# A change to a kernel

A Trainium2 kernel in raw Bass. Each change is traced through the code before it is run; then its result is given, and at the end why.

## The inputs

From the reference program:

~~~python
D_MODEL = 1024
BATCH = 1
SEQ = 512
DEPTH = 1
HEAD_DIM = 64
DIL_CONFIGS = ((128, 1), (512, 4), (2048, 16))
N_DIL_GROUPS = 3
DIL_HEADS = 4
DIL_WIDTH = DIL_HEADS * HEAD_DIM
MOBA_HEADS = 8
MOBA_WIDTH = MOBA_HEADS * HEAD_DIM
MOBA_BLOCK = 256
MOBA_TOPK = 3
MOBA_QCHUNK = 16
RMS_EPS = 1e-6
NEG_INF = -1e30
SPLIT_SIZES = (N_DIL_GROUPS * 3 * DIL_WIDTH, DIL_WIDTH, 3 * MOBA_WIDTH, MOBA_WIDTH, D_MODEL, D_MODEL)
IN_COLS = N_DIL_GROUPS * 3 * DIL_WIDTH + DIL_WIDTH + 4 * MOBA_WIDTH + 2 * D_MODEL
kernel_name = 'hybrid_dilated_moba_gated'
_drawn_inputs = setup_inputs
def setup_inputs(seed: int = 0) -> dict:
    key = jax.random.key(seed)
    ks = jax.random.split(key, 8)
    x = jax.random.normal(ks[0], (BATCH, SEQ, D_MODEL), jnp.float32)
    norm_g = 1.0 + 0.05 * jax.random.normal(ks[1], (DEPTH, D_MODEL), jnp.float32)
    w_in = jax.random.normal(ks[2], (DEPTH, D_MODEL, IN_COLS), jnp.float32) * D_MODEL ** -0.5
    b_merge = 0.1 * jax.random.normal(ks[3], (DEPTH, 2 * D_MODEL), jnp.float32)
    w_pa = jax.random.normal(ks[4], (DEPTH, DIL_WIDTH, D_MODEL), jnp.float32) * DIL_WIDTH ** -0.5
    w_pb = jax.random.normal(ks[5], (DEPTH, MOBA_WIDTH, D_MODEL), jnp.float32) * MOBA_WIDTH ** -0.5
    w_out = jax.random.normal(ks[6], (DEPTH, D_MODEL, D_MODEL), jnp.float32) * D_MODEL ** -0.5
    final_g = 1.0 + 0.05 * jax.random.normal(ks[7], (D_MODEL,), jnp.float32)
    return {'x': x, 'norm_g': norm_g, 'w_in': w_in, 'b_merge': b_merge,
            'w_pa': w_pa, 'w_pb': w_pb, 'w_out': w_out, 'final_g': final_g}
def setup_inputs(seed=0):
    import zlib
    import numpy as np
    out = dict(_drawn_inputs(seed))
    spreads = {}
    factors = {'norm_g': 3.942, 'b_merge': 8.0}
    for name, (base, spread) in spreads.items():
        noise = np.random.default_rng([zlib.crc32(name.encode()), seed]).standard_normal(out[name].shape)
        drawn = base * np.exp(spread * noise) if base else spread * noise
        out[name] = jnp.asarray(drawn.astype(out[name].dtype))
    for name, factor in factors.items():
        out[name] = (out[name] * factor).astype(out[name].dtype)
    return out
~~~

## The kernel

This version passes the check below. Parts that the changes do not touch are left out, as marked.

~~~python
from contextlib import ExitStack
import concourse.bass as bass
from concourse import mybir
import numpy as np
F32 = mybir.dt.float32
F32R = mybir.dt.float32r
I32 = mybir.dt.int32
ALU = mybir.AluOpType
ACT = mybir.ActivationFunctionType
AX = mybir.AxisListType
P = 128
SEQ = 512
D = 1024
TT = SEQ // P
KT_D = D // P
HD = 64
HU = 4
UW = HU * HD
EPS = 1e-6
BIG = 1e32
# ... lines 21 to 26 stand in the diff
DIL = [1, 4, 16]
C_A = NDIL * 3 * UW
# ... lines 29 to 37 left out
for u, kind in enumerate(UNITS):
# ... lines 39 to 50 left out
OPS = []
for kind, c in PARTS:
# ... lines 53 to 58 left out
for part in PARTS:
# ... lines 60 to 64 left out
for kind, c in LOADS[len(CHUNKS):]:
# ... lines 66 to 72 left out
for m in reversed(range(len(SPLITS))):
# ... lines 74 to 76 left out
    elif item[1] < 2:
# ... lines 78 to 80 left out
assert all(DUE[a] <= DUE[b] for a, b in zip(SPLITS, SPLITS[1:]))
def first_due(q):
# ... lines 83 to 89 stand in the diff
NWS = len(W_PLACES)
NWB = 5
# ... lines 92 to 94 left out
NRAW = 3
# ... lines 96 to 102 left out
LOAD_OF = {item: n for n, item in enumerate(LOADS)}
def step_kind(n):
    return CHUNKS[n // 2][0]
# ... lines 106 to 113 left out
def pbank(n):
    return n % 2
# ... lines 116 to 122 left out
    return sum(1 for m in range(n) if in_residues(m))
def taken_count(n):
    return sum(1 for m in range(n + 1)
               if m % 2 == n % 2 and not stacks(m) and not in_residues(m))
# ... lines 127 to 145 left out
    for i, (at, n) in enumerate(prow(kind)):
# ... lines 147 to 152 left out
    T_KEYS.append((sum(n for _, n in T_KEYS), max(SEQ - P * _kt, 256)))
# ... lines 154 to 169 left out
HEADS = []
# ... lines 171 to 173 left out
    x.n, x.unit, x.kind = h, h // HU, UNITS[h // HU]
    x.local, x.pair, x.part = h % HU, (h % HU) // 2, HD * (h % 2)
    x.fills, x.rows, x.blocks, x.minima = fills(x.kind), prow(x.kind), blocks(x.kind), minima(x.kind)
    x.s0, x.m0, x.t0 = _s, _m, _t
# ... lines 178 to 184 left out
assert TURN_BANK.index(2) % 2 == 0
# ... lines 186 to 188 left out
    return 6 * (h // HU + 1) + h % HU
# ... lines 190 to 201 stand in the diff
def gated_in(slot):
    return [n for n, g in enumerate(GATED) if g[0] == slot]
# ... lines 204 to 209 stand in the diff
        def sb(name, shape, dt, stack=top):
            return stack.enter_context(nc.sbuf_tensor(name, shape, dt))
        def sem(name):
            return top.enter_context(nc.semaphore(name))
        raw = sb("raw", [P, NRAW, KT_D * 256], F32)
        wstack = ExitStack()
# ... lines 216 to 224 left out
        o_dil = sb("o_dil", [P, NDIL, TT, UW], F32, ostack)
        with ExitStack() as stack:
            V_odd = sb("V_odd", [P, TT, UW], F32, stack)
# ... lines 228 to 240 left out
        ident = sb("ident", [P, P], F32)
# ... lines 242 to 265 left out
        astack = ExitStack()
# ... lines 267 to 269 left out
        with ExitStack() as stack:
            V_even = sb("V_even", [P, TT, UW], F32, stack)
            with ExitStack() as inner:
                fold_one = sb("fold_one", [P, 4, 256], F32, inner)
            ws_fifth = sb("ws_fifth", [P, 2, 512], F32R, stack)
        V_split_even = sb("V_split_even", [P, TT, HU, 2, HD], F32R, astack)
# ... lines 276 to 282 stand in the diff
            third_full = sb("third_full", [P, 512], F32, stack)
            third_parts = sb("third_parts", [P, 2, 512], F32R, stack)
        pT_hi = sb("pT_hi", [P, T_WIDE], F32R, astack)
        pT_lo = sb("pT_lo", [P, T_WIDE], F32R, astack)
        o_lows = sb("o_lows", [HD, SEQ], F32, astack)
        o_full = sb("o_full", [P, 4, SEQ], F32, astack)
        zf = sb("zf", [P, 6, SEQ], F32, astack)
        dil_T = sb("dil_T", [P, 2, SEQ], F32, astack)
# ... lines 291 to 293 left out
        gdif = sb("gdif", [P, NDIL * TT, NDIL, HU], F32, astack)
        gexp = sb("gexp", [P, NDIL * TT, NDIL, HU], F32, astack)
        gsum = sb("gsum", [P, NDIL * TT, NDIL, HU], F32, astack)
        gtot = sb("gtot", [P, NDIL * TT, HU], F32, astack)
        grec = sb("grec", [P, NDIL * TT, HU], F32, astack)
        coef = sb("coef", [P, NDIL * TT, HU], F32, astack)
        fmin = sb("fmin", [P, 2 * HU, TT], F32, astack)
        fsum = sb("fsum", [P, 2 * HU, TT], F32, astack)
# ... lines 302 to 308 stand in the diff
        t_two = sb("t_two", [P, 4, 2, 512], F32R)
        with ExitStack() as stack:
            gate_first = sb("gate_first", [P, 4, SEQ], F32, stack)
        merged_first = sb("merged_first", [P, 4, SEQ], F32R)
# ... lines 313 to 321 left out
        ps = top.enter_context(nc.psum_tensor("ps", [P, 8, 512], F32))
        def ybank(d):
            return TB if d == ND - 1 else SB
        SB, TB, PVB, MB = 2, 4, 6, 7
        TURN_BANKS = [TB, TB + 1, MB]
# ... lines 327 to 354 left out
        folds_out = [sem(f"folds_out{i}") for i in range(4)]
        wq_in = [sem(f"wq_in{i}") for i in range(2)]
        ws_ready = sem("ws_ready")
        ws_hi = sem("ws_hi")
# ... lines 359 to 364 stand in the diff
        third_out = [sem(f"third_out{i}") for i in range(2)]
# ... lines 366 to 391 left out
        folded_hi = sem("folded_hi")
        folded_lo = sem("folded_lo")
# ... lines 394 to 405 left out
        proj_taken = [sem(f"proj_taken{b}") for b in range(2)]
# ... lines 407 to 412 left out
        misc_taken = sem("misc_taken")
# ... lines 414 to 417 left out
        turned = sem("turned")
        turn_taken = [sem(f"turn_taken{b}") for b in range(3)]
        valued = sem("valued")
        v_split_hi = sem("v_split_hi")
        turned_hi = sem("turned_hi")
        frec_ready = sem("frec_ready")
        normed = sem("normed")
        o_lows_ready = sem("o_lows_ready")
        values_taken = sem("values_taken")
# ... lines 427 to 432 left out
        gexp_ready = sem("gexp_ready")
        coef_ready = sem("coef_ready")
        o_scaled = sem("o_scaled")
# ... lines 436 to 497 left out
        def fold_full(n):
            return fold_two[:, :, :] if n % 2 else fold_one[:, :, :]
# ... lines 500 to 551 left out
        def residue_order(kind, t):
            return t if kind in (BAND, FULL) else t.rearrange("p (i r) -> p r i", r=TT)
        def residue_major(kind, t):
            return t if kind in (BAND, FULL) else t.rearrange("p (r i) -> p r i", r=TT)
        def nmin(h, i, n=1):
            if h.unit < NDIL:
                return stats[:, i:i + n, 8 * h.unit + h.local]
            return fmin[:, h.n - NDIL * HU, i:i + n]
        def row_sum(h, i):
# ... lines 561 to 570 stand in the diff
        def halves(e):
            return slice(HD * e, HD * e + HD), slice(HD - HD * e, 2 * HD - HD * e)
        def before_in_place(n):
            last = HEADS[HU * (n // 6 - 1) + 2 * (n % 2) + 1]
            return last.s0 + len(last.fills)
        def turn_taken_wait(eng, fill):
            b = TURN_BANK[fill]
            eng.wait_ge(turn_taken[b], bank_turns(b, fill + 1))
# ... lines 579 to 589 left out
        def _(sp):
            for i in range(TT):
                sp.dma_start(xs[:, i, :], x_t[:, i, :]).then_inc(x_in[i], 16)
            def place_values(u):
                V = V_odd if u % 2 else V_even
# ... lines 595 to 604 left out
                    heads = KTs[:, 2 * j + e, :, :].bitcast(F32)
                    sp.dma_start(heads[other, :, :], heads[same, :, :]).then_inc(k_copied[j], 16)
# ... lines 607 to 613 stand in the diff
                    sp.wait_ge(folds_out[k], 16)
                else:
# ... lines 616 to 621 stand in the diff
            def load_fold(m):
                sp.dma_start(folded[:, m, :, :, :].rearrange("p e k c -> p (e k c)").bitcast(F32),
                             folds_dram[:, m, :]).then_inc(folds_in[m], 16)
            for n, (k, c) in enumerate(LOADS):
# ... lines 626 to 636 left out
                slot, s = raw[:, n % NRAW, :], raw_in[n % NRAW]
# ... lines 638 to 646 left out
                elif k == "y":
                    at = P * c
                    dst = slot[:, 0:6 * P].rearrange("p (k c) -> p k c", k=6)
                    sp.dma_start(dst[:, 0:2, :], w_pa_t[:, :, at:at + P]).then_inc(s, 16)
                    sp.dma_start(dst[:, 2:6, :], w_pb_t[:, :, at:at + P]).then_inc(s, 16)
                else:
                    dst = slot.rearrange("p (k c) -> p k c", k=KT_D)
                    if n == 0:
                        at = CHUNKS[c][1]
                        sp.dma_start(dst[:, :, 0:P], w_in_t[:, :, at:at + P]).then_inc(first_half_in[0], 16)
                        sp.dma_start(dst[:, :, P:256], w_in_t[:, :, at + P:at + 256]).then_inc(first_half_in[1], 16)
# ... lines 658 to 669 stand in the diff
                    sp.wait_ge(scored, _s)
                    for m in (1, 0, 2):
                        load_fold(m)
                if (k, c) == ("r", 0):
                    sp.wait_ge(valued, NH)
                    load_fold(3)
            sp.wait_ge(masked, _s)
            sp.dma_start(fg[:, :], final_g.partition_broadcast(P)).then_inc(fg_in, 16)
# ... lines 678 to 696 left out
        def _(pool):
# ... lines 698 to 728 left out
            link(nc.gpsimd.affine_select(out=d_quad[:], in_=d_quad[:], compare_op=ALU.is_ge, fill=BIG, base=0,
# ... lines 730 to 735 stand in the diff
            pool.wait_ge(first_half_in[0], 16)
            nc.gpsimd.tensor_copy(hi[:, low_k, :], src[:, low_k, :]).then_inc(first_hi, 1)
            pool.wait_ge(first_hi, 1)
            nc.gpsimd.tensor_tensor(lo[:, low_k, :], src[:, low_k, :], hi[:, low_k, :].bitcast(F32),
                                    ALU.subtract).then_inc(first_lo, 1)
            nc.gpsimd.tensor_copy(hi[:, high_k, :], src[:, high_k, :]).then_inc(hi_ready, 1)
            pool.wait_ge(hi_ready, 1)
            nc.gpsimd.tensor_tensor(lo[:, high_k, :], src[:, high_k, :], hi[:, high_k, :].bitcast(F32),
                                    ALU.subtract).then_inc(lo_ready, 1)
            pool.wait_ge(first_half_in[1], 16)
            src, kt = raw_half(1)
            nc.gpsimd.tensor_copy(ring(w_hi, 1, kt), src).then_inc(hi_ready, 1)
            def normalise(h):
                pool.wait_ge(frec_ready, h.n - NDIL * HU + 1)
                for i, (at, n) in enumerate(h.rows):
                    row = probs[:, h.n % 2, at:at + n]
                    nc.gpsimd.tensor_tensor(row, row, frec[:, h.n - NDIL * HU, i:i + 1].broadcast_to([P, n]),
# ... lines 753 to 758 stand in the diff
                nc.gpsimd.tensor_tensor(o, o, c.unsqueeze(2).broadcast_to([P, TT * HU, HD]),
# ... lines 760 to 766 stand in the diff
                if item[0] == "wo":
                    k = item[1]
                    nc.gpsimd.tensor_tensor(wo("lo", k), raw_out(k), wo("hi", k).bitcast(F32),
                                            ALU.subtract).then_inc(lo_ready, 1)
# ... lines 771 to 773 left out
                nc.gpsimd.tensor_tensor(slot_of(w_lo, o), op_source(item), slot_of(w_hi, o).bitcast(F32),
                                        ALU.subtract).then_inc(lo_ready, 1)
            def third_sum(k):
                pool.wait_ge(wq_in[k % 2], 16 * (k // 2 + 1))
# ... lines 778 to 784 stand in the diff
                pool.wait_ge(third_hi, k + 1)
                hi, lo = (third_place(k)[:, e, :] for e in range(2))
                nc.gpsimd.tensor_tensor(lo, third_full[:, :], hi.bitcast(F32), ALU.subtract).then_inc(third_lo, 1)
            def add_to(dst, src, done):
                nc.gpsimd.tensor_tensor(dst, dst, src, ALU.add).then_inc(done, 1)
            def weigh(i, e, done):
                cols = res(i)[:, 512 * e:512 * e + 512]
                nc.gpsimd.tensor_tensor(cols, cols, fg[:, 512 * e:512 * e + 512], ALU.mult).then_inc(done, 1)
# ... lines 793 to 836 left out
        def _(pe):
# ... lines 838 to 867 left out
            def step_pieces(n):
# ... lines 869 to 891 left out
                def value_rows(i, ks):
                    t = 2 * (n % 2) + i
                    for k in ks:
# ... lines 895 to 899 left out
                        last = pe.matmul(o, hh, wl, start=False, stop=(k == KT_D - 1))
                    if i == 1 and ks[-1] == KT_D - 1:
                        last.then_inc(projected, 1)
# ... lines 903 to 906 left out
                first = pieces[0]
# ... lines 908 to 922 stand in the diff
                if f == 0:
                    pe.wait_ge(k_copied[h.pair], 32 * (h.unit + 1))
                    pe.wait_ge(stacked, q_stacks_before(q_step) + h.local % 2 + 1)
# ... lines 926 to 928 left out
                for i, at, k0, nk in h.fills[f][2]:
                    rows = slice(P * i, P * i + P)
                    if h.kind in RESIDUE:
                        last = pe.matmul(bank[:, at:at + 2 * nk].rearrange("p (a c) -> p a c", a=2),
# ... lines 933 to 958 left out
            def values(h):
# ... lines 960 to 965 left out
                else:
                    for j in range(2):
                        proj_taken_wait(pe, unit_step(h.unit, "v", j))
                if h.kind == FULL:
                    if h.n == NDIL * HU:
                        pe.wait_ge(zeros_ready, 2)
                    for kt, (at, n) in enumerate(T_KEYS):
                        for t in (pT_hi, pT_lo):
                            last = pe.matmul(ps[:, PVB, SEQ - n:SEQ],
                                             split_values(h.unit)[:, kt, h.local, :, :].rearrange("p a c -> p (a c)"),
                                             t[:, at:at + n], start=(kt == 0 and t is pT_hi),
# ... lines 977 to 982 stand in the diff
                    for b, kt in mine:
                        last = pe.matmul(ps[:, PVB, HD * i:HD * i + HD], probsT[:, P * b:P * b + P],
                                         V[:, kt, HD * h.local:HD * h.local + HD],
                                         start=((b, kt) == mine[0]), stop=((b, kt) == mine[-1]))
                last.then_inc(valued, 1)
            for s in range(NS):
                score, turn = [], []
                if s in SCORES:
                    h = HEADS[SCORES[s]]
                    score = [lambda h=h, f=f: scores(h, f) for f in range(len(h.fills))]
                if s in TURNS:
# ... lines 994 to 1000 stand in the diff
                if score:
# ... lines 1002 to 1004 left out
                for i, piece in enumerate(pieces):
# ... lines 1006 to 1011 left out
            def product(o):
                _, q, p = OPS[o]
# ... lines 1014 to 1118 left out
        def _(act):
# ... lines 1120 to 1128 left out
            def split_high(item):
# ... lines 1130 to 1132 left out
                if item[0] == "wo":
# ... lines 1134 to 1141 left out
                    nc.scalar.copy(wo("hi", m), raw_out(m)).then_inc(hi_ready, 1)
# ... lines 1143 to 1145 left out
                o = OP_OF[item]
                slot_free_wait(act, o)
# ... lines 1148 to 1159 stand in the diff
                nc.scalar.copy(ws_place(j)[:, 0, :], ps[:, MB, :]).then_inc(ws_hi, 1)
            def ws_store(j):
                act.wait_ge(ws_lo, j + 1)
                act.dma_start(wsums_dram[:, W_KEPT[j % 3], j // 3, :, :].rearrange("p e c -> p (e c)"),
                              ws_place(j).rearrange("p e c -> p (e c)").bitcast(F32)
                              ).then_inc(ws_out[j % NWB], 16)
            def third_high(k):
                act.wait_ge(third_ready, k + 1)
                if k > 1:
# ... lines 1169 to 1174 stand in the diff
                act.dma_start(wsums_dram[:, 2, k, :, :].rearrange("p e c -> p (e c)"),
                              third_place(k).rearrange("p e c -> p (e c)").bitcast(F32)
                              ).then_inc(third_out[k % 2], 16)
# ... lines 1178 to 1219 left out
            def take_step(n):
# ... lines 1221 to 1223 left out
                if kind in ("k", "q", "v"):
# ... lines 1225 to 1227 left out
                    if kind in "kq":
                        for e in range(2):
                            same, _ = halves(e)
                            dst = KTs[same, 2 * j + e, 0, :] if kind == "k" else QTs[same, 2 * j + e, :]
                            nc.scalar.activation(residue_major(UNITS[u], dst), residue_order(UNITS[u], src[same, :]),
# ... lines 1233 to 1246 stand in the diff
                                           src).then_inc(v_rows_ready, 1)
                elif kind == "z":
                    act.wait_ge(projected, n + 1)
                    nc.scalar.activation(zf[:, n - NZ0, :], src, ACT.Tanh, scale=0.5).then_inc(z_tanh, 1)
                elif kind in ("ra", "rb"):
                    act.wait_ge(projected, n + 1)
                    b = kind == "rb"
                    act.wait_ge(turned, _t)
                    nc.scalar.activation(gate(b, 0, j), src, ACT.Tanh, scale=0.5,
                                         bias=hbias[:, 8 * b + j:8 * b + j + 1]).then_inc(proj_taken[pbank(n)], 1)
            def take_turns(h):
                for f in range(h.tfills):
                    if h.kind == FULL:
                        act.wait_ge(turned, h.t0 + f + 1)
                        act.wait_ge(valued, h.n)
# ... lines 1262 to 1264 left out
                        src, dst = ps[:, TURN_BANKS[f], 0:n], turned_columns(pT_hi, f)
# ... lines 1266 to 1271 stand in the diff
                            act.wait_ge(valued, h.n)
                        n = P * len(h.blocks[4 * f:4 * f + 4])
                        nc.scalar.copy(probsT[:, 512 * f:512 * f + n],
                                       ps[:, TB, 0:n]).then_inc(turn_taken[0], 1)
            def exps(h, between):
                for i, (at, n) in enumerate(h.rows):
# ... lines 1278 to 1282 left out
                    if i == 1:
# ... lines 1284 to 1292 stand in the diff
                act.wait_ge(exp_ready, TT * HU * (g + 1))
                cols = slice(8 * g, 8 * g + 8)
                act.dma_start(by_position(g)[:, :, cols], stats[:, :, cols]).then_inc(stats_out, 16)
            def load_stats():
                act.wait_ge(stats_out, 16 * NDIL)
                for g in range(NDIL):
                    dst = stats3[:, TT * g:TT * g + TT, :, :].rearrange("p n g c -> p n (g c)")
                    act.dma_start(dst, by_position(g)).then_inc(stats_in, 16)
# ... lines 1301 to 1315 left out
            for s in range(NS):
# ... lines 1317 to 1338 left out
                for n in gated_in(s - 2):
                    _, w, c = GATED[n]
                    if n == 0:
                        act.wait_ge(misc_ready, len(MISC))
                    if w == "a":
                        act.wait_ge(dil_gated, c + 1)
                    else:
# ... lines 1346 to 1352 stand in the diff
                    take_o_lows(HEADS[VALUES[s]])
                if s in TURNS:
                    take_turns(HEADS[TURNS[s]])
                if s == COEF - 1:
# ... lines 1357 to 1427 left out
        def _(dve):
# ... lines 1429 to 1470 left out
            def stack_parts(n):
                unit = UNITS[n // 6]
                for e in range(2):
# ... lines 1474 to 1476 left out
                    if step_kind(n) == "q":
                        hi, lo = (residue_major(unit, QTs[rows, 2 * (n % 2) + e, :]) for rows in (same, other))
                        nc.vector.scalar_tensor_tensor(out=lo, in0=src, scalar=HD ** -0.5,
                                                       in1=hi.bitcast(F32), op0=ALU.mult,
                                                       op1=ALU.subtract).then_inc(stacked, 1)
                    else:
                        hi, lo = (residue_major(unit, KTs[same, 2 * (n % 2) + e, part, :]) for part in range(2))
                        nc.vector.tensor_tensor(lo, src, hi.bitcast(F32), ALU.subtract).then_inc(k_low, 1)
            def take_step(n):
# ... lines 1486 to 1492 stand in the diff
                                            hi.bitcast(F32), ALU.subtract).then_inc(proj_taken[pbank(n)], 1)
                elif kind == "z":
                    z = zf[:, n - NZ0, :]
# ... lines 1496 to 1512 stand in the diff
            def gate_moba(c):
                dve.wait_ge(values_taken, NDIL * HU + 2 * c + 2)
                proj_taken_wait(dve, NZ0 + 2 + c)
                z = zf[:, 2 + c, :]
                nc.vector.tensor_tensor(z, o_full[:, c, :], z, ALU.mult).then_inc(moba_gated, 1)
# ... lines 1518 to 1521 left out
            def gated_lows(n):
                _, w, c = GATED[n]
                t = c if w == "a" else 2 + c
                dve.wait_ge(gated_hi, n + 1)
                nc.vector.tensor_tensor(gat_lo[:, t, :], zf[:, t, :], gat_hi[:, t, :].bitcast(F32),
                                        ALU.subtract).then_inc(gated_lo, 1)
# ... lines 1528 to 1534 stand in the diff
                            src = src.rearrange("p (a c) -> p a c", a=2)
# ... lines 1536 to 1541 stand in the diff
                            dve.wait_ge(valued, h.n)
                        n = P * len(h.blocks[4 * f:4 * f + 4])
                        nc.vector.tensor_copy(probsT[:, 512 * f:512 * f + n],
                                              ps[:, TB + 1, 0:n]).then_inc(turn_taken[1], 1)
            def mask_fill(h, f):
                lo, hi, _ = h.fills[f]
                dve.wait_ge(scored, h.s0 + f + 1)
                if h.n >= 2 and f == 0:
                    last = HEADS[h.n - 2]
                    dve.wait_ge(turned, last.t0 + last.tfills)
                at = pfill(h.kind, f)
                dst = probs[:, h.n % 2, at + lo:at + hi]
                if h.kind in RESIDUE:
                    dist = (d_quad if h.kind == QUAD else d_hex)[:, :].unsqueeze(1).broadcast_to([P, 2, P])
                    dst = dst.rearrange("p (i c) -> p i c", i=2)
# ... lines 1557 to 1574 left out
            def softmax_in(h, between):
                k = 0
                for f in range(len(h.fills)):
                    mask_fill(h, f)
                    if f == min(1, len(h.fills) - 1):
                        between()
                    while k < len(h.minima) and h.minima[k][2] < f:
                        min_rows(h, k)
                        k += 1
                while k < len(h.minima):
# ... lines 1585 to 1597 stand in the diff
                dve.wait_ge(stats_in, 16 * NDIL)
                m = [stats3[:, :, g, 0:HU] for g in range(NDIL)]
                link(nc.vector.tensor_tensor(gmin[:], m[0], m[1], ALU.min))
                link(nc.vector.tensor_tensor(gmin[:], gmin[:], m[2], ALU.min))
                nc.vector.tensor_tensor(gdif[:], gmin[:].unsqueeze(2).broadcast_to([P, NDIL * TT, NDIL, HU]),
                                        stats3[:, :, :, 0:HU], ALU.subtract).then_inc(gdif_ready, 1)
            def coef_end():
                dve.wait_ge(gexp_ready, 1)
                link(nc.vector.tensor_tensor(gsum[:], gexp[:], stats3[:, :, :, HU:2 * HU], ALU.mult))
                link(nc.vector.tensor_tensor(gtot[:], gsum[:, :, 0, :], gsum[:, :, 1, :], ALU.add))
                link(nc.vector.tensor_tensor(gtot[:], gtot[:], gsum[:, :, 2, :], ALU.add))
# ... lines 1609 to 1616 stand in the diff
                dve.wait_ge(consumed, OP_OF[("y", d, 1)] + 1)
                if c == 0:
# ... lines 1619 to 1629 left out
                nc.vector.tensor_tensor(merged_part("lo", d), ps[:, ybank(d), :], merged_part("hi", d).bitcast(F32),
                                        ALU.subtract).then_inc(mrg_lo_ready, 1)
# ... lines 1632 to 1677 left out
            def fold(n):
# ... lines 1679 to 1693 left out
                elif n == 2:
                    dve.wait_ge(folded_lo, 1)
                    add(hi[0], hi[2], ALU.subtract, 1)
                    add(out, lo[0], ALU.add, 2)
                    add(out, lo[2], ALU.subtract, 3)
                else:
                    dve.wait_ge(folded_lo, 2)
# ... lines 1701 to 1707 stand in the diff
                _, q, p = OPS[o]
# ... lines 1709 to 1788 left out
                nc.vector.tensor_tensor(ms_part(n, "lo", c), ms_bank(n, c), ms_part(n, "hi", c).bitcast(F32),
                                        ALU.subtract).then_inc(ms_lo, 1)
# ... lines 1791 to 1795 left out
            for s in range(NS):
# ... lines 1797 to 1800 left out
                for n in gated_in(s - 1):
                    _, w, c = GATED[n]
                    (gate_dilated if w == "a" else gate_moba)(c)
# ... lines 1804 to 1813 stand in the diff
                    coef_end()
                if s in VALUES:
                    take_values(HEADS[VALUES[s]])
                if s in SCORES and HEADS[SCORES[s]].kind == FULL:
                    recips(HEADS[SCORES[s]])
# ... lines 1819 to 1947 left out
~~~

## The check

Each version is built for the chip and then run in the instruction-level simulator with its race detector on. The run must end, and the outputs must be finite and agree with the reference within bounds. A version can fail by a data race, a semaphore race, a deadlock, NaN or inf, wrong values, a read of memory that it has not written, or a refusal by the build. The simulator fills memory that was never written with NaN and refuses most reads of bytes that still belong to an earlier tile.

## Change 1, to the kernel above

~~~diff
--- before.py
+++ after.py
@@ -21,6 +21,7 @@
 BAND, QUAD, HEX, FULL = range(4)
 UNITS = [BAND, QUAD, HEX, FULL, FULL]
 RESIDUE = (QUAD, HEX)
+SPLIT = (BAND, FULL)
 NU = len(UNITS)
 NH = NU * HU
 NDIL = 3
@@ -83,7 +84,9 @@
     return OP_OF[("r", q, 0)] - AHEAD
 FOLD_SLOTS = [2, 3, 4, 10]
 FOLD_COUNT = [0, 3, 5, 8, 10]
-FOLD_STORES = [7, 8, 9, 9]
+FOLD_STORES = [6, 7, 8, 9]
+EARLY_AT = [0, 1, 2, 2]
+COEF_LOAD = 18
 W_PLACES = [(12, 1), (13, 1), (14, 1), (15, 1), (16, 0), (16, 1), (17, 1), (18, 1), (19, 1), (20, 1), (21, 1), (22, 0)]
 W_END = (22, 1)
 W_KEPT = [0, 1, 3]
@@ -190,12 +193,10 @@
 SCORES = {scores_slot(h): h for h in range(NH)}
 TURNS = {scores_slot(h) + 1: h for h in range(NH)}
 VALUES = {scores_slot(h) + 2: h for h in range(NH)}
-MISC = []
 COEF = scores_slot(NDIL * HU - 1) + 2
 COEF_END = COEF + 5
-SCALED = [COEF + 6, COEF + 6, COEF + 7]
-NTURN = 2
-MISC += [(COEF + 7 + 2 * g + c, (c, g)) for g in range(NTURN) for c in range(2)]
+SCALED = [COEF + 8, COEF + 6, COEF + 7]
+MISC = [(COEF_END + 1, "coef")] + [(COEF + 9 + c, c) for c in range(2)]
 LAST_MISC = scores_slot(NH - 1) + 2
 GATED = [(LAST_MISC, "a", 0), (LAST_MISC, "b", 0), (LAST_MISC, "b", 1),
          (LAST_MISC + 1, "a", 1), (LAST_MISC + 1, "b", 2), (LAST_MISC + 1, "b", 3)]
@@ -204,6 +205,7 @@
 def hybrid_layer_program(nc, x, norm_g, w_in, b_merge, w_pa, w_pb, w_out, final_g, out):
     stats_dram = nc.dram_tensor("stats_by_position", (SEQ, NDIL * 8), F32, kind="Internal").ap()
     folds_dram = nc.dram_tensor("folds", (P, 4, 2048), F32, kind="Internal").ap()
+    coef_dram = nc.dram_tensor("coef_by_head", (2, 2, SEQ), F32, kind="Internal").ap()
     wsums_dram = nc.dram_tensor("output_weight_sums", (P, 4, 4, 2, 512), F32, kind="Internal").ap()
     top = ExitStack()
     with top:
@@ -276,7 +278,10 @@
         with ExitStack() as stack:
             probsT = sb("probsT", [P, 7 * P], F32, stack)
             early = ExitStack()
-            folded_early = sb("folded_early", [P, 4, 2, 4, 256], F32R, early)
+            folded_early = sb("folded_early", [P, 3, 2, 4, 256], F32R, early)
+            band_hi = sb("band_hi", [P, 8 * P], F32R, early)
+            band_lo = sb("band_lo", [P, 8 * P], F32R, early)
+            band_lows = sb("band_lows", [HD, SEQ], F32, early)
             early.close()
             wq_raw = sb("wq_raw", [P, 2, 2, D], F32, stack)
             ws_parts = sb("ws_parts", [P, 3, 2, 512], F32R, stack)
@@ -302,7 +307,9 @@
         frec = sb("frec", [P, 2 * HU, TT], F32, astack)
         with ExitStack() as stack:
             V_rows = sb("V_rows", [P, TT, UW], F32, stack)
-        third_again = sb("third_again", [P, 2, 512], F32R, astack)
+        with ExitStack() as stack:
+            third_again = sb("third_again", [P, 2, 512], F32R, stack)
+        coef_rows = sb("coef_rows", [P, 2, SEQ], F32, astack)
         astack.close()
         hstack.close()
         t_three = sb("t_three", [P, 4, 2, 512], F32R)
@@ -359,6 +366,9 @@
         ws_lo = sem("ws_lo")
         ws_out = [sem(f"ws_out{i}") for i in range(NWB)]
         zeros_ready = sem("zeros_ready")
+        band_zeros = sem("band_zeros")
+        coef_out = sem("coef_out")
+        coef_in = sem("coef_in")
         third_ready = sem("third_ready")
         third_hi = sem("third_hi")
         third_lo = sem("third_lo")
@@ -561,10 +571,18 @@
             if h.unit < NDIL:
                 return stats[:, i, 8 * h.unit + HU + h.local:8 * h.unit + HU + h.local + 1]
             return fsum[:, h.n - NDIL * HU, i:i + 1]
+        BAND_PIECES = [[(0, 512, 0)], [(0, 256, 512), (256, P, 896)]]
+        BAND_HIGHS = 3 * HU
+        def band_out(c):
+            return o_dil[:, BAND, :, :].rearrange("p t c -> p (t c)")[:, SEQ * c:SEQ * c + SEQ]
+        def coef_turned():
+            return gdif[0:TT * HU, :, :, :].rearrange("p n g h -> p (n g h)")[:, 0:P]
+        def lows_count(h):
+            return h.n + 1 if h.kind == BAND else h.n - NDIL * HU + HU + 1
         def split_values(u):
             return V_split_odd if u % 2 else V_split_even
         def v_steps_before(n):
-            return sum(1 for m in range(n) if step_kind(m) == "v" and UNITS[m // 6] == FULL)
+            return sum(1 for m in range(n) if step_kind(m) == "v" and UNITS[m // 6] in SPLIT)
         def turned_columns(t, f):
             t = t[:, T_FILL * f:T_FILL * f + T_FILL]
             return t if f < 2 else t.rearrange("p (a b c) -> p a b c", a=2, b=2)[:, :, 0, :]
@@ -607,7 +625,7 @@
             def store_fold(m):
                 sp.wait_ge(folded_lo, m + 1)
                 sp.dma_start(folds_dram[:, m, :],
-                             folded_early[:, m, :, :, :].rearrange("p e k c -> p (e k c)").bitcast(F32)
+                             folded_early[:, EARLY_AT[m], :, :, :].rearrange("p e k c -> p (e k c)").bitcast(F32)
                              ).then_inc(folds_out[m], 16)
             def load_output_weights(k):
                 if k < 2:
@@ -616,6 +634,16 @@
                     sp.wait_ge(ws_ready, 3 * (k - 1))
                     sp.wait_ge(third_ready, k - 1)
                 sp.dma_start(wq_raw[:, k % 2, :, :], w_out_t[:, :, k, :]).then_inc(wq_in[k % 2], 16)
+            def place_coef():
+                sp.wait_ge(misc_taken, 1)
+                rows = coef_dram.rearrange("c e (t s) -> (c e t) s", t=TT)
+                sp.dma_start(rows, coef_turned()).then_inc(coef_out, 16)
+                sp.wait_ge(coef_out, 16)
+                sp.wait_ge(third_out[1], 32)
+                for c in range(2):
+                    for e in range(2):
+                        sp.dma_start(coef_rows[HD * e:HD * e + HD, c, :],
+                                     coef_dram[c, e, :].partition_broadcast(HD)).then_inc(coef_in, 16)
             def load_sum(n, t):
                 sp.dma_start(t[:, :, :, :].rearrange("p k e c -> p (k e c)").bitcast(F32),
                              wsums_dram[:, n, :, :, :].rearrange("p k e c -> p (k e c)")).then_inc(t_in[n], 16)
@@ -658,12 +686,14 @@
                     else:
                         at = CHUNKS[c][1] if k == "w" else (C_RA, C_RB)[SEVEN[c][0]] + 256 * SEVEN[c][1]
                         sp.dma_start(dst, w_in_t[:, :, at:at + 256]).then_inc(s, 16)
-                if n in FOLD_STORES:
+                if n in FOLD_STORES[:3]:
                     store_fold(FOLD_STORES.index(n))
                 if n in W_LOADS:
                     load_output_weights(W_LOADS.index(n))
                 if n == FOLD_STORES[3]:
                     store_fold(3)
+                if n == COEF_LOAD:
+                    place_coef()
                 if n == len(CHUNKS) - 1:
                     for m in range(4):
                         sp.wait_ge(folds_out[m], 16)
@@ -730,6 +760,8 @@
                                          pattern=[[-1, P]], channel_multiplier=1))
             nc.gpsimd.iota(d_hex[:].bitcast(I32), [[-1, P]], base=0, channel_multiplier=1).then_inc(consts_ready, 1)
             pool.wait_ge(consts_ready, 2)
+            for t in (band_hi, band_lo):
+                nc.gpsimd.tensor_scalar(t[:, 6 * P:7 * P], ident[:], 0.0, None, ALU.mult).then_inc(band_zeros, 1)
             src, kt = raw_half(0)
             hi, lo = ring(w_hi, 0, kt), ring(w_lo, 0, kt)
             low_k, high_k = slice(0, FIRST_K), slice(FIRST_K, KT_D)
@@ -753,6 +785,13 @@
                                             ALU.mult).then_inc(normed, 1)
             def scale_group(g):
                 pool.wait_ge(values_taken, HU * (g + 1))
+                if g == BAND:
+                    pool.wait_ge(coef_in, 64)
+                    out_rows = o_dil[:, BAND, :, :].rearrange("p t c -> p (t c)")
+                    nc.gpsimd.tensor_tensor(dil_T[:, :, :].rearrange("p c s -> p (c s)"), out_rows,
+                                            coef_rows[:, :, :].rearrange("p c s -> p (c s)"),
+                                            ALU.mult).then_inc(o_scaled, 1)
+                    return
                 pool.wait_ge(coef_ready, NDIL)
                 o = o_dil[:, g, :, :].rearrange("p t (h c) -> p (t h) c", c=HD)
                 c = coef[:, TT * g:TT * g + TT, :].rearrange("p t h -> p (t h)")
@@ -760,7 +799,7 @@
                                         ALU.mult).then_inc(o_scaled, 1)
             def add_residue_groups():
                 quad, hexa = (o_dil[:, g, :, :].rearrange("p t c -> p (t c)") for g in (QUAD, HEX))
-                pool.wait_ge(o_scaled, NDIL)
+                pool.wait_ge(o_scaled, NDIL - 1)
                 nc.gpsimd.tensor_tensor(quad, quad, hexa, ALU.add).then_inc(o_scaled, 1)
             def split_low(item):
                 pool.wait_ge(hi_ready, split_count(item))
@@ -778,7 +817,7 @@
                 if k:
                     pool.wait_ge(third_lo, k)
                 else:
-                    pool.wait_ge(folds_out[3], 16)
+                    pool.wait_ge(valued, HU)
                 nc.gpsimd.tensor_tensor(third_full[:, :], wq(k, 1, 1), wq(k, 0, 1),
                                         ALU.subtract).then_inc(third_ready, 1)
             def third_low(k):
@@ -908,15 +947,21 @@
                 pieces[0] = lambda: (start(), first())
                 return pieces
             misc_begun, third_begun = [0], [0]
-            def turn_misc(m, c, g):
+            def turn_misc(m, at):
                 if m:
                     pe.wait_ge(misc_taken, m)
                 if third_begun[0]:
                     pe.wait_ge(turn_taken[2], third_begun[0])
                 misc_begun[0] += 1
-                pe.wait_ge(o_scaled, 1 if g == BAND else NDIL + 1)
-                for t in range(TT):
-                    last = pe.transpose(ps[:, MB, P * t:P * t + P], o_dil[:, g, t, P * c:P * c + P], ident[:, :])
+                if at == "coef":
+                    pe.wait_ge(coef_ready, 1)
+                    last = pe.transpose(ps[0:TT * HU, MB, 0:P], coef[:, 0:TT, :].rearrange("p a b -> p (a b)"),
+                                        ident[:, :])
+                else:
+                    pe.wait_ge(o_scaled, NDIL)
+                    for t in range(TT):
+                        last = pe.transpose(ps[:, MB, P * t:P * t + P], o_dil[:, QUAD, t, P * at:P * at + P],
+                                            ident[:, :])
                 last.then_inc(misc_ready, 1)
             def scores(h, f):
                 q_step = unit_step(h.unit, "q", h.pair)
@@ -977,6 +1022,18 @@
                                              stop=(kt == TT - 1 and t is pT_lo))
                     last.then_inc(valued, 1)
                     return
+                if h.kind == BAND:
+                    if h.n == 0:
+                        pe.wait_ge(band_zeros, 2)
+                    for kt in (0, 2, 1, 3):
+                        at = P * min(kt, TT - 2)
+                        for t in (band_hi, band_lo):
+                            last = pe.matmul(ps[:, PVB, at:at + 2 * P],
+                                             split_values(h.unit)[:, kt, h.local, :, :].rearrange("p a c -> p (a c)"),
+                                             t[:, 2 * P * kt:2 * P * kt + 2 * P], start=(kt in (0, 2) and t is band_hi),
+                                             stop=(kt == TT - 1 and t is band_lo))
+                    last.then_inc(valued, 1)
+                    return
                 V = V_odd if h.unit % 2 else V_even
                 for i in range(TT):
                     mine = [(b, kt) for b, (q, kt, _) in enumerate(h.blocks) if q == i]
@@ -994,7 +1051,7 @@
                     h = HEADS[TURNS[s]]
                     turn = [lambda h=h, f=f: turns(h, f) for f in range(h.tfills)]
                 between = score[:2]
-                misc = [lambda m=m, at=at: turn_misc(m, *at) for m, (slot, at) in enumerate(MISC) if slot == s]
+                misc = [lambda m=m, at=at: turn_misc(m, at) for m, (slot, at) in enumerate(MISC) if slot == s]
                 value = [lambda: values(HEADS[VALUES[s]])] if s in VALUES else []
                 between += misc + value if score else [lambda: None] * 3 * len(value) + value + misc
                 between += score[2:] + turn
@@ -1148,12 +1205,15 @@
                 nc.scalar.copy(slot_of(w_hi, o), op_source(item)).then_inc(hi_ready, 1)
             def fold_high(n):
                 act.wait_ge(folded_full, FOLD_COUNT[n + 1])
-                nc.scalar.copy(folded_early[:, n, 0, :, :], fold_full(n)).then_inc(folded_hi, 1)
+                if n == 3:
+                    act.wait_ge(folds_out[2], 16)
+                nc.scalar.copy(folded_early[:, EARLY_AT[n], 0, :, :], fold_full(n)).then_inc(folded_hi, 1)
             def ws_high(j):
                 if j == 0:
                     act.wait_ge(folded_lo, 4)
-                elif 2 <= j < NWB:
-                    act.wait_ge(folds_out[2 + (j == 4)], 16)
+                    act.wait_ge(valued, HU)
+                elif j == 2:
+                    act.wait_ge(folds_out[3], 16)
                 elif j >= NWB:
                     act.wait_ge(ws_out[j % NWB], 16 * (j // NWB))
                 act.wait_ge(ws_ready, j + 1)
@@ -1169,6 +1229,8 @@
                     act.wait_ge(third_out[k % 2], 16 * (k // 2))
                 elif k:
                     act.wait_ge(v_placed, 16 * TT * 2)
+                else:
+                    act.wait_ge(values_taken, HU)
                 nc.scalar.copy(third_place(k)[:, 0, :], third_full[:, :]).then_inc(third_hi, 1)
             def third_store(k):
                 act.wait_ge(third_lo, k + 1)
@@ -1233,14 +1295,13 @@
                                                  ACT.Copy,
                                                  scale=HD ** -0.5 if kind == "q" else 1.0).then_inc(split_hi, 1)
                     else:
-                        if UNITS[u] == FULL:
-                            act.wait_ge(valued, HU * (u - 1))
+                        if UNITS[u] in SPLIT:
+                            if u:
+                                act.wait_ge(valued, HU * (u - 1))
+                            elif j:
+                                act.wait_ge(folded_lo, 3)
                             nc.scalar.copy(split_values(u)[:, 2 * j:2 * j + 2, :, 0, :],
                                            src.rearrange("p (t h c) -> p t h c", t=2, h=HU)).then_inc(v_split_hi, 1)
-                        elif UNITS[u] == BAND:
-                            V = V_odd if u % 2 else V_even
-                            nc.scalar.copy(V[:, 2 * j:2 * j + 2, :].rearrange("p t c -> p (t c)"),
-                                           src).then_inc(proj_taken[pbank(n)], 1)
                         else:
                             act.wait_ge(v_placed, 16 * TT * (u - 1))
                             nc.scalar.copy(V_rows[:, 2 * j:2 * j + 2, :].rearrange("p t c -> p (t c)"),
@@ -1266,6 +1327,13 @@
                         if f == 2:
                             src = src.rearrange("p (a c) -> p a c", a=2)
                         nc.scalar.copy(dst, src).then_inc(turned_hi, 1)
+                    elif h.kind == BAND:
+                        act.wait_ge(turned, h.t0 + f + 1)
+                        if h.n:
+                            act.wait_ge(valued, h.n)
+                        for at, n, to in BAND_PIECES[f]:
+                            nc.scalar.copy(band_hi[:, to:to + n],
+                                           ps[:, TURN_BANKS[f], at:at + n]).then_inc(turned_hi, 1)
                     elif (h.t0 + f) % 2 == 0:
                         act.wait_ge(turned, h.t0 + f + 1)
                         if h.n:
@@ -1284,9 +1352,9 @@
                         between()
             def take_o_lows(h):
                 act.wait_ge(valued, h.n + 1)
-                if h.n > NDIL * HU:
+                if h.n:
                     act.wait_ge(values_taken, h.n)
-                nc.scalar.copy(o_lows[:, :], ps[HD:2 * HD, PVB, :]).then_inc(o_lows_ready, 1)
+                nc.scalar.copy(band_lows[:, :] if h.kind == BAND else o_lows[:, :], ps[HD:2 * HD, PVB, :]).then_inc(o_lows_ready, 1)
             def by_position(g):
                 return stats_dram.rearrange("(n p) c -> p n c" if DIL[g] == 1 else "(p n) c -> p n c", p=P)
             def store_stats(g):
@@ -1346,7 +1414,7 @@
                         act.wait_ge(moba_gated, c + 1)
                     t = c if w == "a" else 2 + c
                     nc.scalar.copy(gat_hi[:, t, :], zf[:, t, :]).then_inc(gated_hi, 1)
-                lows_due = s in VALUES and HEADS[VALUES[s]].kind == FULL
+                lows_due = s in VALUES and HEADS[VALUES[s]].kind in SPLIT
                 if s in SCORES:
                     exps(HEADS[SCORES[s]], lambda: lows_due and take_o_lows(HEADS[VALUES[s]]))
                 elif lows_due:
@@ -1486,7 +1554,7 @@
                 kind, u, j = step_kind(n), n // 6, n % 2
                 if kind in "kq":
                     stack_parts(n)
-                elif kind == "v" and UNITS[u] == FULL:
+                elif kind == "v" and UNITS[u] in SPLIT:
                     dve.wait_ge(v_split_hi, v_steps_before(n) + 1)
                     hi, lo = (split_values(u)[:, 2 * j:2 * j + 2, :, part, :] for part in range(2))
                     nc.vector.tensor_tensor(lo, ps[:, pbank(n), :].rearrange("p (t h c) -> p t h c", t=2, h=HU),
@@ -1496,17 +1564,18 @@
                     dve.wait_ge(z_tanh, n - NZ0 + 1)
                     nc.vector.scalar_tensor_tensor(out=z, in0=z, scalar=1.0, in1=ps[:, pbank(n), :],
                                                    op0=ALU.add, op1=ALU.mult).then_inc(proj_taken[pbank(n)], 1)
-            def take_misc(m, c, g):
+            def take_misc(m, at):
                 dve.wait_ge(misc_ready, m + 1)
-                src, acc = ps[:, MB, :], dil_T[:, c, :]
-                if g == 0:
-                    nc.vector.tensor_copy(acc, src).then_inc(misc_taken, 1)
+                if at == "coef":
+                    dve.wait_ge(gexp_ready, 1)
+                    nc.vector.tensor_copy(coef_turned(), ps[0:TT * HU, MB, 0:P]).then_inc(misc_taken, 1)
                 else:
-                    dve.wait_ge(misc_taken, m)
-                    acc = residue_order(g, acc)
-                    nc.vector.tensor_tensor(acc, residue_major(g, src), acc, ALU.add).then_inc(misc_taken, 1)
+                    dve.wait_ge(o_scaled, NDIL + 1)
+                    acc = residue_order(QUAD, dil_T[:, at, :])
+                    nc.vector.tensor_tensor(acc, residue_major(QUAD, ps[:, MB, :]), acc,
+                                            ALU.add).then_inc(misc_taken, 1)
             def gate_dilated(c):
-                m = [at for _, at in MISC].index((c, NTURN - 1))
+                m = [at for _, at in MISC].index(c)
                 dve.wait_ge(misc_taken, m + 1)
                 proj_taken_wait(dve, NZ0 + c)
                 nc.vector.tensor_tensor(zf[:, c, :], dil_T[:, c, :], zf[:, c, :], ALU.mult).then_inc(dil_gated, 1)
@@ -1528,7 +1597,7 @@
             def take_turns(h):
                 for f in range(h.tfills):
                     if h.kind == FULL:
-                        dve.wait_ge(turned_hi, 3 * (h.n - NDIL * HU) + f + 1)
+                        dve.wait_ge(turned_hi, BAND_HIGHS + 3 * (h.n - NDIL * HU) + f + 1)
                         n = P * len(h.blocks[4 * f:4 * f + 4])
                         src = ps[:, TURN_BANKS[f], 0:n]
                         if f == 2:
@@ -1536,6 +1605,12 @@
                         nc.vector.tensor_tensor(turned_columns(pT_lo, f), src,
                                                 turned_columns(pT_hi, f).bitcast(F32),
                                                 ALU.subtract).then_inc(turn_taken[f], 1)
+                    elif h.kind == BAND:
+                        for g, (at, n, to) in enumerate(BAND_PIECES[f]):
+                            dve.wait_ge(turned_hi, 3 * h.n + f + g + 1)
+                            low = nc.vector.tensor_tensor(band_lo[:, to:to + n], ps[:, TURN_BANKS[f], at:at + n],
+                                                          band_hi[:, to:to + n].bitcast(F32), ALU.subtract)
+                        low.then_inc(turn_taken[f], 1)
                     elif (h.t0 + f) % 2 == 1:
                         dve.wait_ge(turned, h.t0 + f + 1)
                         if h.n:
@@ -1585,13 +1660,17 @@
                     min_rows(h, k)
                     k += 1
             def take_values(h):
-                if h.unit < NDIL:
+                if h.kind == BAND:
+                    dve.wait_ge(o_lows_ready, lows_count(h))
+                    nc.vector.tensor_tensor(band_out(h.pair)[h.part:h.part + HD, :], ps[0:HD, PVB, :],
+                                            band_lows[:, :], ALU.add).then_inc(values_taken, 1)
+                elif h.unit < NDIL:
                     dve.wait_ge(valued, h.n + 1)
                     nc.vector.tensor_copy(o_dil[:, h.unit, :, HD * h.local:HD * h.local + HD],
                                           ps[:, PVB, 0:UW].rearrange("p (t c) -> p t c", t=TT)
                                           ).then_inc(values_taken, 1)
                 else:
-                    dve.wait_ge(o_lows_ready, h.n - NDIL * HU + 1)
+                    dve.wait_ge(o_lows_ready, lows_count(h))
                     dst = o_full[h.part:h.part + HD, (h.n - NDIL * HU) // 2, :]
                     nc.vector.tensor_tensor(dst, ps[0:HD, PVB, :], o_lows[:, :], ALU.add).then_inc(values_taken, 1)
             def coef_begin():
@@ -1609,8 +1688,10 @@
                 link(nc.vector.reciprocal(grec[:], gtot[:]))
                 for g in range(NDIL):
                     r = slice(TT * g, TT * g + TT)
-                    nc.vector.tensor_tensor(coef[:, r, :], gexp[:, r, g, :], grec[:, r, :],
-                                            ALU.mult).then_inc(coef_ready, 1)
+                    dst = coef[:, r, :]
+                    if g == BAND:
+                        dst = dst.rearrange("p a b -> p (a b)").rearrange("p (h t) -> p t h", h=HU)
+                    nc.vector.tensor_tensor(dst, gexp[:, r, g, :], grec[:, r, :], ALU.mult).then_inc(coef_ready, 1)
             def merge(d):
                 c, j = d // 2, d % 2
                 ga, gb_ = (gate(b, c, j) for b in range(2))
@@ -1701,7 +1782,7 @@
                     add(hi[1], out, ALU.subtract, 1)
                     add(out, lo[1], ALU.add, 2)
             def fold_low(n):
-                hi, lo = (folded_early[:, n, e, :, :] for e in range(2))
+                hi, lo = (folded_early[:, EARLY_AT[n], e, :, :] for e in range(2))
                 dve.wait_ge(folded_hi, n + 1)
                 nc.vector.tensor_tensor(lo, fold_full(n), hi.bitcast(F32), ALU.subtract).then_inc(folded_lo, 1)
             def combine(o):
@@ -1804,10 +1885,10 @@
                 misc = [(m, at) for m, (slot, at) in enumerate(MISC) if slot == s]
                 weight_sums((s, 0))
                 if s in SCORES:
-                    softmax_in(HEADS[SCORES[s]], lambda: [take_misc(m, *at) for m, at in misc])
+                    softmax_in(HEADS[SCORES[s]], lambda: [take_misc(m, at) for m, at in misc])
                 else:
                     for m, at in misc:
-                        take_misc(m, *at)
+                        take_misc(m, at)
                 if s == COEF:
                     coef_begin()
                 if s == COEF_END:
~~~

### Trace

1. The diff in order.
- Tables: `SPLIT`, `FOLD_STORES`, `EARLY_AT`, `COEF_LOAD`, `SCALED`, `MISC`.
- Memory: `coef_dram`, a three-slot `folded_early`, `band_hi`, `band_lo`, `band_lows`, `coef_rows`.
- Semaphores: `band_zeros`, `coef_out`, `coef_in`.
- SP: the fold stores move and `place_coef` is added.
- Pool: zero blocks, a band `scale_group`, and new counts on `o_scaled` and `valued`.
- PE: `turn_misc` and the band branch of `values`, in bank PVB.
- ACT: folds, weight sums, split V, band highs and lows.
- DVE: band lows, `take_misc`, `take_values`, coef order, `fold_low`.

2. Early region, offsets in KiB per partition after `probsT`. `folded_early` is 3*8 = 24, `band_hi` is 24..28, `band_lo` 28..32 and `band_lows` 32..34. After `early.close()` come `wq_raw` 0..16, `ws_parts` 16..28, `third_full` 28..30 and `third_parts` 30..34. The end is 34 either way, so the new names add no peak here.

3. Does slot 2 lose fold 2 when fold 3 arrives? `EARLY_AT` is [0,1,2,2]. ACT runs `act.wait_ge(folds_out[2], 16)` before `fold_high(3)`, and the full 16 means the store has read its source. DVE's `fold_low(3)` waits `folded_hi` 4, after that copy. The loads at n=6,7,8,9 issue stores 0,1,2,3, so store 2 precedes store 3 and no circular wait appears.

4. Can weight sums land on live band data? The old waits show that j=2,3,4 use `ws_parts`. The new code waits `valued` >= 4 at j=0 and `folds_out[3]` at j=2. Later copies are on the same in-order ACT stream. `third_full` waits `valued` >= 4, covering `band_lo`; `third_parts` is first written after `values_taken` >= 4, covering `band_lows`. All three overlaps close.

5. V of unit 0 now goes to `V_split_even`, 8 KiB, whose t=2,3 half lies over `fold_one` (4..8 KiB). For j=1 ACT waits `folded_lo` 3, so folds 0 and 2 have been read. DVE waits `v_split_hi` counted by `v_steps_before`, which now includes unit 0; its values are 1, 2 for BAND, then 3 onward. The increments match.

6. Band transposes. Seven blocks in query order are (0,0),(1,0),(1,1),(2,1),(2,2),(3,2),(3,3), in 128-column pieces. Fill 0 puts four at 0..511, and fill 1 puts two at 512..767 and one at 896..1023. Pool zeros 768..895 in both tensors, and PE waits `band_zeros` 2 at h=0. Hence kt owns columns 256*kt..256*kt+255, with kt=3 as [zero, block]. Every byte has a writer.

7. Counts. A band head makes 1+2 = 3 `turned_hi` increments. DVE waits 3h+1 for f=0, then 3h+2 and 3h+3 for f=1. After four heads the total is 12, which is `BAND_HIGHS`. ACT overwrites `band_hi` only after `valued` >= h.n. Each fill still increments its `turn_taken` once.

8. The band product in PVB writes these columns:
- kt=0: 0..255.
- kt=2: 256..511.
- kt=1: 128..383.
- kt=3: `at = P * min(3, 2)` = 256, so 256..511.

The flag is `start=(kt in (0, 2) and t is band_hi)`. Does the second start harm the first group? The Trainium skill's page "PSUM — Partial Sum Buffer" says that a matmul marked first clears written bits over the whole 2 KiB bank in every quadrant it writes, not only over its own columns. The bank is exactly columns 0..511, and the output covers all 128 partitions.

9. Run it for head 0. kt=0 high overwrites 0..255 and sets their bits; kt=0 low adds. kt=2 high clears all 512 bits, then writes and sets 256..511; its low part adds. kt=1 high, start False, writes 128..383. At 256..383 the bits are set, so it adds. At 128..255 the bits are clear, so it overwrites. kt=1 low adds there. kt=3 adds at 256..511.

10. Result by query tile:
- Tile 0, columns 0..127, keeps kt=0.
- Tile 1, columns 128..255, holds kt=1 alone; the kt=0 product is gone.
- Tile 2 holds kt=2 + kt=1 + zero.
- Tile 3 holds kt=2 + kt=3.

Block (q=1, kt=0) is one of the seven band blocks, so its lost probabilities are nonzero for most of those queries. The loop over `mine`, which BAND heads used before, finished each 64-column region before the next start, and FULL uses one start only. Neither depended on bits that a later start had cleared.

11. Take-out: ACT copies rows 64..127 to `band_lows` after `valued`, and DVE adds rows 0..63 after `o_lows_ready` 1..4. FULL head 12 then waits 12-12+4+1 = 5. ACT and DVE reads of PVB are ordered. The values are finite.

12. Coefficients: `coef` for BAND is stored in (h t) order, 16 columns, giving a [16,128] transpose. `gdif[0:16]` has 144 columns and is reused after `gexp_ready`. The DRAM rows (c e t) agree with h=2c+e. Four DMAs give `coef_in` 64. `coef_rows` may share bytes with `third_again`; `third_out[1]` 32 covers k=1 and k=3.

13. `SCALED` puts QUAD at COEF+6, HEX at +7 and BAND at +8. The add waits 2, PE waits 3 and DVE waits 4. The call site of `add_residue_groups` is left out, so the identity of the third increment is not settled. SP blocking at load 18 until `misc_taken` 1 also depends partly on lines left out; the printed lines show no cycle.

14. The firm finding is the second start in PVB. By the PSUM page's rule for the chip it acts on every schedule, in all four band heads, and drops tile 1's previous-block contribution with no race and no NaN. The forecast is finite wrong output. The remaining doubts are step 13's omitted lines and whether the error exceeds the bound; 128 of 512 positions losing part of a softmax sum in one of three groups should exceed it.

Verdict before the run: it gives wrong values (chance of passing: 17 in 100).

### Result

The version failed with a data race.

~~~text
PsumBankConflict: PSUM bank conflict (core 0): DVE READ(ps) and the earlier Activation READ(ps) both use PSUM bank 5, partitions 0-31, and nothing orders them: the earlier instruction is Activation instruction #54 and engine DVE is only synchronized with Activation instructions through #53.
Prior Instruction I-4110 : ACT TensorCopy out=[dt.float32r@band_hi_set+896:[[1024, 128], [1, 128]]] in=[dt.float32@ps_set+2816:[[4096, 128], [1, 128]]]  update:S[turned_hi]++1
Current Instruction I-5173 : DVE TensorTensor wait:S[turned_hi]>=2 out=[dt.float32r@band_lo_set+512:[[1024, 128], [1, 256]]] in=[dt.float32@ps_set+2560:[[4096, 128], [1, 256]], dt.float32@band_hi_set+512:[[1024, 128], [1, 256]]] op=AluOpType.subtract 
~~~

## Trying a fix

DVE #I-5173 is head 0's first piece of fill 1: it waits `turned_hi` >= 2 and reads PSUM bank 5, columns 0..255. ACT #I-4110 reads bank 5 from column 256 into `band_hi` 896; it is the third increment. With h.n=0, f=1, g=0 the line `3 * h.n + f + g + 1` gives 2, so ACT's second copy may still read the bank beside DVE. Disjoint columns do not help. DVE has to wait for every high of the fill, 3h+1 or 3h+3; a wait before the loop keeps both pieces. Fill 0 has one piece and no such gap. Separately, step 9's second start in PVB still drops kt=0's product in columns 128..255, so only the head's first product may carry the start.

~~~diff
--- before.py
+++ after.py
@@ -1031,5 +1031,5 @@
                             last = pe.matmul(ps[:, PVB, at:at + 2 * P],
                                              split_values(h.unit)[:, kt, h.local, :, :].rearrange("p a c -> p (a c)"),
-                                             t[:, 2 * P * kt:2 * P * kt + 2 * P], start=(kt in (0, 2) and t is band_hi),
+                                             t[:, 2 * P * kt:2 * P * kt + 2 * P], start=(kt == 0 and t is band_hi),
                                              stop=(kt == TT - 1 and t is band_lo))
                     last.then_inc(valued, 1)
@@ -1607,6 +1607,6 @@
                                                 ALU.subtract).then_inc(turn_taken[f], 1)
                     elif h.kind == BAND:
-                        for g, (at, n, to) in enumerate(BAND_PIECES[f]):
-                            dve.wait_ge(turned_hi, 3 * h.n + f + g + 1)
+                        dve.wait_ge(turned_hi, 3 * h.n + 2 * f + 1)
+                        for at, n, to in BAND_PIECES[f]:
                             low = nc.vector.tensor_tensor(band_lo[:, to:to + n], ps[:, TURN_BANKS[f], at:at + n],
                                                           band_hi[:, to:to + n].bitcast(F32), ALU.subtract)
~~~

Both ACT copies of fill 1 end before DVE enters bank 5; ACT waits on nothing that DVE does between them, so the later wait closes no cycle. With one start, kt=2 meets cleared bits in 256..511 and overwrites, and kt=1 and kt=3 add. This rests on the start clearing the whole bank. The likeliest hidden faults are the order of `o_scaled` increments and the `valued` waits whose call sites are left out. Chance of passing: 66 in 100.

The patched version passed the check.

The run confirms that the patched version passes in the simulator; it was not run on a chip. The patch cures the conflict and gives up one overlap: DVE's low of columns 0..255 with ACT's second copy. The start hunk was not tested alone, so no run shows what it alone changes. "only the head's first product may carry the start" holds for this interleaved order; column groups that finish before the next start may each carry one, as in the loop over `mine`.

## Why change 1 failed

The deciding rule is in the message and on the Trainium skill's PSUM page: two different engines may not use one bank and quadrant at once, two reads and disjoint columns included. Before the change each BAND fill was copied by one engine alone, ACT or DVE by the parity of `h.t0 + f`, and a FULL fill had a single ACT copy that DVE waited for.

The second fault's rule is on the same page: a start clears the written bits of the whole bank in the quadrants it writes, and a product without a start overwrites where a bit is clear. The loop over `mine`, which BAND heads used before, finished each 64-column group before the next start.

A chip could be harmed too if the two reads overlap in time: the page reports a collision error and wrong data for overlapping ScalarE and VectorE reads.

The trace in hindsight. Step 7 counted rightly but stopped short. It wrote that DVE waits "3h+2 and 3h+3 for f=1" and that the total of 12 is `BAND_HIGHS`. It matched each wait to the piece being read and never asked where ACT's next copy was reading. Step 11 checked ACT and DVE reads only in PVB. Step 14's "no race" was false: the turn bank had the conflict.

Steps 8 to 10 found a separate fault under the PSUM page's rule. The failing run stopped at the conflict and shows nothing of it. The patched version removes it: kt=0 clears the bank once and kt=2 then overwrites clear columns. Step 13's doubts led to no failure in the patched version's run.

To carry over. Accesses by two different engines to one PSUM bank and quadrant must be ordered, reads and disjoint columns included. When one engine copies a bank in several pieces and another reads it piece by piece, check each read against every copy, not only against the piece it consumes. Where nothing makes the copying engine wait for the reader, the reader's first wait must cover the last copy from that bank and quadrant.
